# A change to a kernel

A Trainium2 kernel in raw Bass. Each change is traced through the code before it is run; then its result is given, and at the end why.

## The inputs

From the reference program:

~~~python
D_MODEL = 1024
BATCH = 1
SEQ = 256
DEPTH = 1
HEAD_DIM = 64
N_Q_HEADS = 8
N_KV_HEADS = 2
Q_PER_KV = N_Q_HEADS // N_KV_HEADS
ATTN_WIDTH = N_Q_HEADS * HEAD_DIM
KV_WIDTH = N_KV_HEADS * HEAD_DIM
WINDOW = 128
ATTN_BLOCK = WINDOW
ROPE_THETA = 10000.0
CONV_WIDTH = D_MODEL - ATTN_WIDTH
CONV_K = 3
IN_PROJ_WIDTH = ATTN_WIDTH + 2 * KV_WIDTH + 3 * CONV_WIDTH
SPLITS = (ATTN_WIDTH, ATTN_WIDTH + KV_WIDTH, ATTN_WIDTH + 2 * KV_WIDTH,
          ATTN_WIDTH + 2 * KV_WIDTH + CONV_WIDTH, ATTN_WIDTH + 2 * KV_WIDTH + 2 * CONV_WIDTH)
PEER_HEADS = 8
PEER_KEYS = 128
PEER_EXPERTS = PEER_KEYS * PEER_KEYS
PEER_TOPK = 16
PEER_QDIM = 256
PEER_HALF = PEER_QDIM // 2
PEER_CHUNK = 128
N_MOD = 6
EPS = 1e-6
NEG = -1e30
N_META = 16
S5_WIDTH = D_MODEL // 2
S5_GROUP = 16
S5_GROUPS = S5_WIDTH // S5_GROUP
S5_STATE = 64
DT_MIN = 1e-3
DT_MAX = 1e-1
M_HEADS = 4
M_DK = D_MODEL // 8
M_DV = D_MODEL // 4
M_QK_WIDTH = M_HEADS * M_DK
M_V_WIDTH = M_HEADS * M_DV
M_CHUNK = 64
def setup_inputs(seed=0):
    out = dict(first_inputs(seed))
    for name, value in second_inputs(seed + 1).items():
        if name != "x":
            out[name + "_2"] = value
    return out
def setup_inputs(seed=0):
    import zlib
    import numpy as np
    out = dict(_drawn_inputs(seed))
    spreads = {}
    factors = {'norm1_g': 6.857,
     'q_norm_g': 8.0,
     'k_norm_g': 8.0,
     'sinks': 64.0,
     'attn_out_g': 8.0,
     'conv_out_g': 8.0,
     'norm2_g': 8.0,
     'peer_wq': 3.906,
     'peer_subkeys': 3.933,
     'peer_u': 4.337,
     'peer_v': 3.873,
     'qk_conv_b_2': 8.0,
     's5_lambda_re_2': 64.0,
     's5_lambda_im_2': 58.248,
     's5_log_dt_2': 60.952,
     's5_b_re_2': 64.0,
     's5_b_im_2': 64.0,
     's5_c_re_2': 64.0,
     's5_c_im_2': 64.0,
     'm_norm_g_2': 7.803,
     'ln1_b_2': 2.681,
     'b_up_2': 4.607,
     'ln2_b_2': 2.759}
    for name, (base, spread) in spreads.items():
        noise = np.random.default_rng([zlib.crc32(name.encode()), seed]).standard_normal(out[name].shape)
        drawn = base * np.exp(spread * noise) if base else spread * noise
        out[name] = __import__('jax').numpy.asarray(drawn.astype(out[name].dtype))
    for name, factor in factors.items():
        out[name] = (out[name] * factor).astype(out[name].dtype)
    return out
~~~

## The kernel

This version passes the check below. Parts that the changes do not touch are left out, as marked.

~~~python
from contextlib import ExitStack
import math
import numpy as np
import concourse.bass as bass
from concourse import mybir
ALU = mybir.AluOpType
ACT = mybir.ActivationFunctionType
F32 = mybir.dt.float32
U32 = mybir.dt.uint32
I32 = mybir.dt.int32
X = mybir.AxisListType.X
P = 128
D = 1024
KD = D // P
SEQ = 256
TT = SEQ // P
META = 16
LEN = META + SEQ
HD = 64
NQ, NKV = 8, 2
QPK = NQ // NKV
AW = NQ * HD
QKW = (NQ + NKV) * HD
CW = D - AW
CT = CW // P
THETA = 10000.0
EPS = 1e-6
LN_EPS = 1e-5
NEG = -1e30
HEADS, KEYS, TOPK = 8, 128, 16
HP = 2 * HEADS
S5G, S5H, S5P = 32, 16, 64
SI = S5G * S5P // P
MH, DK, DV = 4, 128, 256
FF = 4 * D
ALPHA = 2.0 ** 0.25
LOWEST = -3.0e38
TWO_PI = 2.0 * math.pi
C1 = 6.28125
C2 = float(np.float32(np.round((TWO_PI - C1) * 2.0 ** 22) / 2.0 ** 22))
C3 = TWO_PI - C1 - C2
PI_IN = 3.1415925
RING = 3
CHUNK = 4096
GW = 12
STEPS = 8
NR = 6
ACC = 4
ROUTE = 2 * TOPK
EXPERTS = HEADS * TOPK
SUM_BANK = 2
WQ_AT = {4: 8, 6: 9, 8: 10, 10: 11, 20: 12, 24: 13, 28: 14, 32: 15}
SCORE_AT = {12: 2, 34: 3}
PACK = [("c", KD), ("conv_w", 3 * CT), ("conv_g", CT), ("b_uqk", 12), ("qk_w", 32), ("qk_b", 8),
        ("lam_re", SI), ("lam_im", SI), ("s5_d", 4), ("b_up", FF // P)]
PACK_AT, PACK_W = {}, 0
for _name, _w in PACK:
    PACK_AT[_name] = (PACK_W, PACK_W + _w)
    PACK_W += _w
U0, Q0, K0, V0, O0, IF0, GS0, GM0 = 0, 512, 1024, 1536, 2560, 3584, 3592, 4616
def plan():
    chunks, groups = [], []
    def add(name, w, c, n, k0=0, kt=KD, gs=()):
        chunks.append((name, w, k0, kt, c, n))
        groups.append(list(gs))
    def ada(lo, hi):
        for i in range(lo, hi):
            add("ada", "ada_w", 512 * i, 512, gs=[("ada", i)])
    ada(0, 4)
    add("in1", "w_in", 0, 512, gs=[("q1", t) for t in range(TT)])
    add("in1", "w_in", 512, 256, gs=[("kv1", t) for t in range(TT)])
    for j, nm in enumerate(("cb", "cc", "cu")):
        add("in1", "w_in", 768 + 512 * j, 512, gs=[(nm, m) for m in range(4)])
    ada(4, 12)
    for n in range(2):
        add("out1", "w_out", 512 * n, 512, gs=[("out1", TT * n + t) for t in range(TT)])
    for n in range(4):
        add("wq", "peer_wq", 512 * n, 512, gs=[("wq", 4 * n + m) for m in range(4)])
    by_tile = [(nm + str(t), m) for t in range(TT) for nm in ("u", "q2", "k2") for m in range(4)]
    for nm, c in (("u", U0), ("q2", Q0), ("k2", K0)):
        add("in2", "w_in_2", c, 512, gs=by_tile if nm == "k2" else [])
    for n in range(2):
        add("in2", "w_in_2", V0 + 512 * n, 512, gs=[("v2", 3 * n + t) for t in range(3)])
    for nm, c in (("o2", O0), ("gs", GS0), ("gm", GM0)):
        for n in range(2):
            add("in2", "w_in_2", c + 512 * n, 512, gs=[(nm, TT * n + t) for t in range(TT)])
    for n in range(2):
        add("glu", "s5_w_glu_2", D * n, D, kt=4, gs=[("glu", 4 * n + i) for i in range(4)])
    for n in range(2):
        add("mo", "m_w_out_2", 512 * n, 512, gs=[("mo", TT * n + t) for t in range(TT)])
# ... lines 91 to 97 left out
CHUNKS, GROUPS = plan()
LAST_USE = {i: gs[-1] for i, gs in enumerate(GROUPS) if gs}
LAST_WQ = max(i for i, c in enumerate(CHUNKS) if c[0] == "wq")
for _i, _nm in enumerate(("u1", "q21", "k21")):
    LAST_USE[LAST_WQ + 1 + _i] = (_nm, 3)
NARROW = {("wq", _i): (0, 1) for _i in range(8, HP)}
for _i in range(4):
    NARROW.update({("u0", _i): (6, 7), ("q20", _i): (6, 7), ("k20", _i): (0, 1)})
GROUP_BANK, GROUP_USE = {}, {}
# ... lines 107 to 116 left out
def build(nc, T, out):
    with ExitStack() as ctx:
        def sb(name, shape, dt=F32):
            return ctx.enter_context(nc.sbuf_tensor(name, shape, dt))
        def sem(name):
            return ctx.enter_context(nc.semaphore(name))
        def over(ap, axis, n):
            ap = ap.unsqueeze(axis)
            shape = list(ap.shape)
            shape[axis] = n
            return ap.broadcast_to(shape)
        ring = sb("weight_ring", [P, RING, CHUNK])
        xres = sb("xres", [P, TT, D])
        featT = sb("featT", [P, KD, LEN])
        hbuf = sb("hbuf", [P, TT, D])
        modr = sb("modr", [P, 6 * D])
        wk = sb("work", [P, 8704])
        G = sb("gathered", [P, GW * D])
# ... lines 135 to 140 left out
        iota_t = sb("iota_t", [P, LEN])
        iota16 = sb("iota16", [P, TOPK])
        zeros = sb("zeros", [P, P])
        rope_t = sb("rope_t", [P, 4, TT, HD // 2])
        inv_freq = sb("inv_freq", [P, HD // 2])
        uT = sb("uT", [P, 4, LEN])
        expert_idx = sb("expert_idx", [P, 2, ROUTE], U32)
        expert_gate = sb("expert_gate", [P, 2, ROUTE])
        bn = sb("bn", [P, TT, 2, 6])
        mv = sb("mean_var", [P, TT + 1, 2])
        dots = sb("dots", [P, TOPK])
        gel = sb("gel", [P, TOPK])
        wgt = sb("wgt", [P, TOPK])
        st = sb("stats", [P, 96])
        pos_i = sb("pos_i", [P, TT], I32)
# ... lines 156 to 161 left out
        psum = ctx.enter_context(nc.psum_tensor("psum", [P, 8, 512], F32))
        def pk(name):
            a, b = PACK_AT[name]
            return pack[:, a:b]
# ... lines 166 to 168 left out
        S = G[:, 3840:4864].rearrange("p (j k) -> p j k", j=QPK)
# ... lines 170 to 183 left out
        qpT = wk[:, 0:4096].rearrange("p (a t) -> p a t", a=HP)
        skT = wk[:, 4096:6144].rearrange("p (a k) -> p a k", a=HP)
        rt = wk[:, 6144:8704]
        cand = rt[:, 512:1024].rearrange("p (h n) -> p h n", h=2)
        onehot = rt[:, 1024:1536]
        vals = rt[:, 1536:1600].rearrange("p (a k) -> p a k", a=4)
        ids_u = rt[:, 1600:1664].bitcast(U32).rearrange("p (a k) -> p a k", a=4)
        ids_f = rt[:, 1664:1728].rearrange("p (h s k) -> p h s k", s=2, k=TOPK)
        top = rt[:, 1728:1760].rearrange("p (h k) -> p h k", h=2)
        pos_u = rt[:, 1760:1792].bitcast(U32).rearrange("p (h k) -> p h k", h=2)
        ab_u = rt[:, 1792:1856].bitcast(U32).rearrange("p (s n) -> p s n", s=2)
        ab_f = rt[:, 1856:1920].rearrange("p (s n) -> p s n", s=2)
        pick = rt[:, 1920:1984].rearrange("p (s n) -> p s n", s=2)
        rsm = rt[:, 1984:1988]
        sc = wk[:, 0:4096].rearrange("p (b t a k) -> p b t a k", b=4, t=TT, a=4)
        rows = G[:, :].rearrange("p (s n) -> p s n", s=NR)
        diag = modr[:, 0:D].rearrange("p (s n) -> p s n", s=8)
        peer_out = modr[:, D:2 * D]
        ln0_g, ln0_b = vec[:, 0:D], vec[:, D:2 * D]
        xmeta = wk[0:META, 4096:5120]
        bc_raw = wk[:, 5120:6144].rearrange("p (s i h) -> p s i h", s=4, i=SI)
        bb = wk[:, 6144:7168].rearrange("p (s i h) -> p s i h", s=4, i=SI)
        bd = wk[:, 7168:8192].rearrange("p (s n) -> p s n", s=2)
        s5c = wk[:, 8192:8448].rearrange("p (s i) -> p s i", s=16)
        s5k = wk[:, 8448:8464].bitcast(I32)
        turn_b = [mask[:, :, :].rearrange("p b (i n) -> p (b i) n", n=16),
                  rope_t[:, :, :, :].rearrange("p a t (i n) -> p (a t i) n", n=16)]
        turn_ang_a = wk[:, 0:544].rearrange("p (s i n) -> p s i n", s=2, i=SI)
        turn_ang_b = wk[:, 544:1056].rearrange("p (s i n) -> p s i n", s=2, i=SI)
        turn_k = wk[:, 1056:1328].bitcast(I32).rearrange("p (i n) -> p i n", i=SI)
        turn_kf = wk[:, 1328:1600].rearrange("p (i n) -> p i n", i=SI)
# ... lines 215 to 226 left out
        row_b = G[0:MH, 11392:12208].rearrange("p (s n) -> p s n", s=3)
        QW = 4 * LEN
        s5t = [wk[:, QW * i:QW * (i + 1)].rearrange("p (i n) -> p i n", i=4) for i in range(8)]
        PT = wk[:, 0:3072].rearrange("p (b h n) -> p b h n", b=3, h=MH)
        hm = wk[:, 3072:5120].rearrange("p (t n) -> p t n", t=TT)
        tmp2 = wk[:, 5120:7168].rearrange("p (t n) -> p t n", t=TT)
        ffT = wk[:, 0:8192].rearrange("p (k n) -> p k n", k=FF // P)
        m_norm, ln1_g, ln1_b = vec[:, 0:D], vec[:, D:2 * D], vec[:, 2 * D:3 * D]
        ln2_g, ln2_b = modr[:, 0:D], modr[:, D:2 * D]
        fin = G[:, 0:2048].rearrange("p (t n) -> p t n", t=TT)
        ring_full = [sem(f"ring_full{i}") for i in range(RING)]
        bank_full = [sem(f"bank_full{i}") for i in range(8)]
        bank_free = [sem(f"bank_free{i}") for i in range(8)]
        turned = sem("turned")
        turn_read = sem("turn_read")
        row_full = [sem(f"row_full{i}") for i in range(NR)]
        slot_free = [sem(f"slot_free{i}") for i in range(NR)]
        S_ = {}
        def flag(name):
            if name not in S_:
                S_[name] = sem(name)
            return S_[name]
        def group_wait(eng, name, i):
            g = (name, i)
            eng.wait_ge(bank_full[GROUP_BANK[g]], GROUP_USE[g] + 1)
        def bank_of(name, i):
            return psum[:, GROUP_BANK[(name, i)], :]
        def read_out(ins, name, i):
            ins.then_inc(bank_free[GROUP_BANK[(name, i)]], 1)
        block = ctx.enter_context(nc.Block())
        ss, sd, rs = (st[:, 2 * i:2 * i + 2] for i in range(3))
        qss, qrs = st[:, 12:32], st[:, 32:52]
# ... lines 259 to 280 left out
        turns += [("if", c, 0) for c in range(2)] + [("bd", c, 0) for c in range(2)]
        turns += [("ga", 0, 0), ("den", 0, 0)]
        for nm in ("hm", "mix", "hb"):
            turns += [(nm, t, q) for t in range(TT) for q in range(2)]
        turn_no = {u: n for n, u in enumerate(turns)}
        def turn_bank(*u):
            return psum[:, 4 + turn_no[u] % 2, :]
        def turn_wait(eng, *u):
            eng.wait_ge(turned, turn_no[u] + 1)
        def turn_read_wait(eng, *u):
            eng.wait_ge(turn_read, turn_no[u] + 1)
        def read_wait(eng, name, i):
            g = (name, i)
            eng.wait_ge(bank_free[GROUP_BANK[g]], GROUP_USE[g] + 1)
        def summed_wait(eng, t):
            e = EXPERTS * (t + 1) - 1
            eng.wait_ge(slot_free[e % NR], e // NR + 1)
        def tile_range(t):
            return (0 if t == 0 else META + P), META + (t + 1) * P
        def rowvec(name, lo, hi):
            return T[name][lo:hi].partition_broadcast(P)
        @block.sync
        def _(sp):
            for c, (_, w, k0, kt, col, n) in enumerate(CHUNKS):
                if c >= RING:
                    if c - RING in LAST_USE:
                        group_wait(sp, *LAST_USE[c - RING])
                    else:
                        sp.wait_ge(flag("down_used"), c - RING - (len(CHUNKS) - 8) + 1)
                dst = ring[:, c % RING, 0:kt * n].rearrange("p (k n) -> p k n", k=kt)
                src = T[w].rearrange("(k p) n -> p k n", p=P)[:, k0:k0 + kt, col:col + n]
                sp.dma_start(dst, src).then_inc(ring_full[c % RING], 16)
                if c == LAST_WQ + RING:
# ... lines 314 to 331 left out
        def _(pool):
# ... lines 333 to 337 left out
            pool.iota(iota_t[:, :], [[1, LEN]], base=0, channel_multiplier=0,
                      allow_small_or_imprecise_dtypes=True)
            pool.iota(iota16[:, :], [[1, TOPK]], base=0, channel_multiplier=0,
                      allow_small_or_imprecise_dtypes=True)
            for j in range(HD // 2):
                pool.memset(inv_freq[:, j:j + 1], float(np.float32(THETA) ** np.float32(-2.0 * j / HD)))
            pool.drain()
            pool.affine_select(out=ident[:, :], in_=ident[:, :], compare_op=ALU.not_equal, fill=1.0,
                               base=0, pattern=[[-1, P]], channel_multiplier=1)
            pool.affine_select(out=mask[:, 0, :], in_=mask[:, 0, :], compare_op=ALU.is_gt, fill=NEG,
                               base=0, pattern=[[1, P]], channel_multiplier=-1)
            pool.affine_select(out=mask[:, 1, :], in_=mask[:, 1, :], compare_op=ALU.is_ge, fill=NEG,
                               base=0, pattern=[[-1, P]], channel_multiplier=1)
            pool.affine_select(out=causal[:, :], in_=causal[:, :], compare_op=ALU.is_ge, fill=0.0,
                               base=0, pattern=[[1, P]], channel_multiplier=-1)
            pool.memset(eps_c, EPS)
            pool.memset(ln_eps_c, LN_EPS)
            pool.drain().then_inc(flag("consts"), 1)
            for e in range(TT * EXPERTS):
                r, k, slot = e // ROUTE, e % ROUTE, e % NR
                if k == 0:
                    pool.wait_ge(flag("idx_ready"), r + 1)
                if e >= NR:
                    pool.wait_ge(slot_free[slot], e // NR)
                pool.indirect_dma_start(
                    rows[:, slot, :], None, T["peer_uv"],
                    bass.IndirectOffsetOnAxis(ap=expert_idx[:, r % 2, k:k + 1], axis=0),
                ).then_inc(row_full[slot], 16)
            for t in range(3):
                for n in range(2):
                    read_wait(pool, "v2", 3 * n + t)
            pool.wait_ge(flag("in_bias2"), 64)
            pool.tensor_tensor(vtok[0:META, 0, :], vtok[0:META, 0, :], vec[0:META, 0:D], ALU.add)
            pool.tensor_tensor(vtok[:, 1:3, :], vtok[:, 1:3, :], over(vec[:, 0:D], 1, TT),
                               ALU.add).then_inc(flag("v_ready"), 1)
            for i, (nm, dst) in enumerate((("o2", otok), ("gs", gs), ("gm", gm))):
                for j in range(2 * TT):
                    read_wait(pool, nm, j)
                pool.tensor_tensor(dst, dst, over(vec[:, D * (i + 1):D * (i + 2)], 1, TT),
                                   ALU.add).then_inc(flag("gate_biased"), 1)
            pool.drain()
            pool.dma_start(m_norm, rowvec("m_norm_g_2", 0, D)).then_inc(flag("in_ln1"), 16)
            pool.dma_start(ln1_g, rowvec("ln1_g_2", 0, D)).then_inc(flag("in_ln1"), 16)
# ... lines 381 to 385 left out
        def _(pe):
            used = [0]
            def begin_turn(*u):
                if turn_no[u] >= 2:
                    pe.wait_ge(turn_read, turn_no[u] - 1)
                return turn_bank(*u)
            def transpose_tile(name, t, src, rows_=P, ready=None):
                for q in range(2):
                    bank = begin_turn(name, t, q)
                    if ready and q == 0:
                        pe.wait_ge(*ready)
                    for j in range(4):
                        k = 4 * q + j
                        last = pe.transpose(bank[:, j * rows_:(j + 1) * rows_],
                                            src[:, k * P:(k + 1) * P], ident[0:rows_, 0:rows_])
                    last.then_inc(turned, 1)
            def next_chunk():
                c = used[0]
                used[0] += 1
                pe.wait_ge(ring_full[c % RING], 16 * (c // RING + 1))
                kt, n = CHUNKS[c][3], CHUNKS[c][5]
                return ring[:, c % RING, 0:kt * n].rearrange("p (k n) -> p k n", k=kt)
            def group(name, i, lhs, rhs, kt, m, n):
                bank, use = GROUP_BANK[(name, i)], GROUP_USE[(name, i)]
                if use:
                    pe.wait_ge(bank_free[bank], use)
                for k in range(kt):
                    last = pe.matmul(psum[0:m, bank, 0:n], lhs(k), rhs(k),
                                     start=(k == 0), stop=(k == kt - 1))
                last.then_inc(bank_full[bank], 1)
            def by_token(name, i, t, w, src, n=512, col=0, kt=KD, base=0, m=P):
                group(name, i, lambda k: src[:, k, base + t * P:base + t * P + m],
                      lambda k: w[:, k, col:col + n], kt, m, n)
            def by_feature(name, i, w, m, lo, hi):
                group(name, i, lambda k: w[:, k, m * P:(m + 1) * P], lambda k: featT[:, k, lo:hi],
                      KD, P, hi - lo)
            def ada(i):
                w = next_chunk()
                group("ada", i, lambda k: crep[:, k, :], lambda k: w[:, k, :], KD, P, 512)
            pe.wait_ge(flag("crep_ready"), 1)
            pe.wait_ge(flag("consts"), 1)
            for i in range(4):
                ada(i)
            def tile_by_tile(name, src, ready, products, turn=None, before=None):
                w = {}
                units = 1 if turn else 2
                def tile(t):
                    if turn:
                        turn(t)
                    else:
                        transpose_tile(name, t, src[:, t, :], ready=(flag(ready), t + 1))
# ... lines 437 to 448 left out
            def two_chunks(nm):
                return [(nm, lambda t: t, 512), (nm, lambda t: TT + t, 512)]
            def first_chunk(name, ready, nm):
                w = next_chunk()
                transpose_tile(name, 0, hbuf[:, 0, :], ready=(flag(ready), 1))
                turn_read_wait(pe, name, 0, 1)
                for t in range(TT):
                    lo, hi = t * P, (t + 1) * P
                    for m in range(4):
# ... lines 458 to 463 left out
                        if t == 0 and m == 2:
                            transpose_tile(name, 1, hbuf[:, 1, :], ready=(flag(ready), 2))
                        if t:
                            last.then_inc(bank_full[bank], 1)
                    if t == 0:
                        turn_read_wait(pe, name, 1, 1)
            tile_by_tile("h1", hbuf, "h1_ready", [("q1", lambda t: t, 512), ("kv1", lambda t: t, 256)])
            for nm in ("cb", "cc", "cu"):
                w = next_chunk()
# ... lines 473 to 523 left out
            def turn_attention(t):
                bank = begin_turn("m", t, 0)
                pe.wait_ge(flag("attn_normed"), t + 1)
                for j in range(4):
                    last = pe.transpose(bank[:, j * P:(j + 1) * P], attn[:, t, j * P:(j + 1) * P],
                                        ident[:, :])
                last.then_inc(turned, 1)
            tile_by_tile("m", None, None, two_chunks("out1"), turn=turn_attention,
                         before="conv_merged")
            def score_step(b):
                for a in range(4 * b, 4 * b + 4):
                    read_wait(pe, "wq", a)
                for t in range(TT):
                    bank = begin_turn("sc", t, b)
                    for j in range(4):
                        last = pe.matmul(bank[:, j * KEYS:(j + 1) * KEYS],
                                         qpT[:, 4 * b + j, t * P:(t + 1) * P], skT[:, 4 * b + j, :],
                                         start=True, stop=True)
                    last.then_inc(turned, 1)
            first_chunk("h2", "h2_ready", "wq")
            pe.wait_ge(flag("in_sk"), 16)
            score_step(0)
            w = next_chunk()
            for m in range(4):
                by_feature("wq", 4 + m, w, m, 0, SEQ)
            score_step(1)
            def sum_expert(e):
                slot = e % NR
                pe.wait_ge(flag("diag_full"), e + 1)
                for half in range(2):
                    mm = pe.matmul(psum[:, SUM_BANK + half, :], diag[:, e % 8, :],
                                   rows[:, slot, D + 512 * half:D + 512 * (half + 1)],
                                   start=(e % EXPERTS == 0), stop=(e % EXPERTS == EXPERTS - 1))
                    mm.then_inc((flag("diag_free"), slot_free[slot])[half], 1)
            in2_chunks = {}
            def tile_columns(nm, t):
                if t == 0:
                    in2_chunks[nm] = next_chunk()
                lo, hi = tile_range(t)
                for m in range(4):
                    by_feature(nm + str(t), m, in2_chunks[nm], m, lo, hi)
            for m in range(4, 8):
                read_wait(pe, "wq", m)
            wq_w = {}
            for e in range(EXPERTS):
                sum_expert(e)
                if e in WQ_AT:
                    a = WQ_AT[e]
                    if a % 4 == 0:
# ... lines 573 to 576 left out
            pe.wait_ge(flag("sum_read"), 1)
            for e in range(EXPERTS):
                sum_expert(EXPERTS + e)
                if e == 40:
                    transpose_tile("meta", 0, xmeta, rows_=META, ready=(flag("meta_ready"), 1))
                    transpose_tile("h0", 0, hbuf[:, 0, :], ready=(flag("h0_ready"), 1))
                    turn_read_wait(pe, "h0", 0, 1)
                if e == 44:
# ... lines 585 to 593 left out
            tile_columns("k2", 0)
            transpose_tile("h0", 1, hbuf[:, 1, :], ready=(flag("h0_ready"), 2))
            turn_read_wait(pe, "h0", 1, 1)
            for nm in ("u", "q2", "k2"):
# ... lines 598 to 625 left out
            def s5_out(q):
                pe.wait_ge(flag("state_ready"), q + 1)
                for i in range(4):
                    for c in range(2):
                        last = pe.matmul(psum[32 * i:32 * i + 32, 6, 0:SEQ], cd[:, c, 4 * q + i, :],
                                         s5t[4 + c][:, i, META:LEN], start=(c == 0), stop=(c == 1))
                last.then_inc(flag("y_full"), 1)
# ... lines 633 to 662 left out
            def glu(z, n, w):
                for t in range(TT):
                    by_token("glu", 4 * z + 2 * n + t, t, w, gyT, col=512 * n, kt=4)
            pe.wait_ge(flag("gy_ready"), 4)
            w = next_chunk()
# ... lines 668 to 687 left out
            def key_tiles(t):
                return [(b, META if b == 0 else P) for b in range(t + 2)]
# ... lines 690 to 722 left out
            for n in range(8):
                w = next_chunk()
                pe.wait_ge(flag("ff_ready"), n + 1)
                for t in range(TT):
                    for half in range(2):
                        for k in range(4):
                            last = pe.matmul(psum[:, 4 + 2 * t + half, :],
                                             ffT[:, 4 * n + k, t * P:(t + 1) * P],
                                             w[:, k, 512 * half:512 * (half + 1)],
                                             start=(n == 0 and k == 0), stop=(n == 7 and k == 3))
                    if n == 7 and t == 0:
# ... lines 734 to 736 left out
        def _(act):
            def load(dst, src, name):
                act.dma_start(dst, src).then_inc(flag(name), 16)
# ... lines 740 to 749 left out
            def root(dst, src, n, eps, name):
                act.activation(dst, src, ACT.Sqrt, scale=1.0 / n, bias=eps).then_inc(flag(name), 1)
            def row_root(src, t, scratch, n, name):
                act.activation(scratch, src, ACT.Square, accum_out=ss[:, t:t + 1])
                act.drain()
                root(sd[:, t:t + 1], ss[:, t:t + 1], n, eps_c, name)
                act.drain()
# ... lines 757 to 761 left out
            act.activation(rope_t[:, 0:2, :, :], rope_t[:, 0:2, :, :], ACT.Sin).then_inc(
                flag("rope_tab"), 1)
            def read_turn(dst, src, *u, func=None, **kw):
                turn_wait(act, *u)
                ins = act.activation(dst, src, func, **kw) if func else act.copy(dst, src)
                ins.then_inc(turn_read, 1)
            def to_features(name, t, lo, width=P):
                for q in range(2):
                    src = turn_bank(name, t, q)[:, 0:4 * width].rearrange("p (j n) -> p j n", j=4)
                    read_turn(featT[:, 4 * q:4 * q + 4, lo:lo + width], src, name, t, q)
            def read_group(dst, name, i, n=512, m=P, func=None, **kw):
                group_wait(act, name, i)
                src = bank_of(name, i)[0:m, 0:n]
                ins = act.activation(dst, src, func, **kw) if func else act.copy(dst, src)
                read_out(ins, name, i)
# ... lines 777 to 801 left out
            def read_attention(t):
                src = turn_bank("m", t, 0).rearrange("p (j n) -> p j n", j=4)
                read_turn(featT[:, 0:4, t * P:(t + 1) * P], src, "m", t, 0)
# ... lines 805 to 824 left out
            def read_scores(b):
                turn_wait(act, "sc", TT - 1, b)
                for t in range(TT):
                    src = turn_bank("sc", t, b).rearrange("p (a k) -> p a k", a=4)
                    read_turn(sc[:, b, t, :, :], src, "sc", t, b)
            def softmax_exp(r):
                act.wait_ge(flag("top_shifted"), r + 1)
                act.activation(top, top, ACT.Exp).then_inc(flag("top_exp"), 1)
# ... lines 833 to 838 left out
            def turn_tables():
                act.wait_ge(flag("turn_args"), 1)
                act.activation(turn_a, turn_ang_a, ACT.Sin)
                act.activation(turn_b[0], turn_ang_b[:, 0, :, :], ACT.Sin)
                act.activation(turn_b[1], turn_ang_b[:, 1, :, :], ACT.Sin).then_inc(flag("turn_tab"), 1)
            def weigh_expert(e):
                r, k, col = e // ROUTE, e % ROUTE, e % TOPK
                act.wait_ge(flag("dot_ready"), e + 1)
                act.activation(gel[:, col:col + 1], dots[:, col:col + 1], ACT.Gelu_apprx_tanh)
                act.drain()
                if k == 0:
                    act.wait_ge(flag("gate_ready"), r + 1)
                act.activation(wgt[:, col:col + 1], gel[:, col:col + 1], ACT.Copy,
                               scale=expert_gate[:, r % 2, k:k + 1])
                act.drain()
                if e >= 8:
                    act.wait_ge(flag("diag_free"), e - 7)
                act.activation(diag[:, e % 8, :], ident[:, :], ACT.Copy,
                               scale=wgt[:, col:col + 1]).then_inc(flag("diag_full"), 1)
            def ln_root(t, name, rows_=P, at=None):
                act.wait_ge(flag(name + "_var"), t + 1)
                at = t if at is None else at
                act.activation(sd[0:rows_, t:t + 1], mv[0:rows_, at, 1:2], ACT.Sqrt,
                               bias=ln_eps_c[0:rows_, :]).then_inc(flag(name + "_sd"), 1)
            def read_columns(nm, t, m):
                lo, hi = tile_range(t)
                if nm == "u":
                    dst = uT[:, m, lo:hi]
                else:
                    dst = qk_in[:, (0 if nm == "q2" else 4) + m, 3 + lo:3 + hi]
                at = 4 * ("u", "q2", "k2").index(nm) + m
                group_wait(act, nm + str(t), m)
                read_out(act.activation(dst, bank_of(nm + str(t), m)[:, 0:hi - lo], ACT.Identity,
                                        bias=pk("b_uqk")[:, at:at + 1]), nm + str(t), m)
            for e in range(EXPERTS):
                weigh_expert(e)
                if e - 1 in WQ_AT:
                    a = WQ_AT[e - 1]
                    read_group(qpT[:, a, :], "wq", a, n=SEQ)
                if e - 1 in SCORE_AT:
                    read_scores(SCORE_AT[e - 1])
                if e % ROUTE == 12:
                    softmax_exp(e // ROUTE + 1)
            for e in range(EXPERTS):
                weigh_expert(EXPERTS + e)
                if e == 26:
                    act.wait_ge(flag("me_var"), 1)
# ... lines 886 to 893 left out
                if e in (61, 63, 65, 67):
                    read_columns("q2", 0, (e - 61) // 2)
                if e % ROUTE == 12 and e < 3 * ROUTE:
                    softmax_exp(4 + e // ROUTE + 1)
                if e == 76:
                    act.wait_ge(flag("in_dt"), 16)
# ... lines 900 to 923 left out
            def s5_read(q):
                if q:
                    act.wait_ge(flag("state_ready"), q)
                for i in range(4):
                    for c in range(2):
                        act.wait_ge(flag("bu_full"), 8 * q + 2 * i + c + 1)
                        act.copy(s5t[6 + c][:, i, :], psum[:, 6 + c, 0:LEN]).then_inc(flag("bu_read"), 1)
            def gelu_y(q):
                act.wait_ge(flag("y_read"), q + 1)
                act.activation(gyT[:, q, :], gyT[:, q, :], ACT.Gelu_apprx_tanh).then_inc(
                    flag("gy_ready"), 1)
            def read_tokens(name, dst):
                for n in range(2):
                    for t in range(TT):
                        read_group(dst[:, t, 512 * n:512 * (n + 1)], name, TT * n + t)
# ... lines 939 to 975 left out
            def read_glu(z):
                for n in range(2):
                    for t in range(TT):
                        dst = (xres, tmp2)[z][:, t, 512 * n:512 * (n + 1)]
                        read_group(dst, "glu", 4 * z + 2 * n + t, func=(None, ACT.Sigmoid)[z])
            read_glu(0)
            read_turn(dens, turn_bank("den", 0, 0)[:, 0:2 * MH], "den", 0, 0)
# ... lines 983 to 1000 left out
        def _(dve):
            def tt(o, a, b, op):
                return dve.tensor_tensor(o, a, b, op)
            def ts(o, a, s1, s2=None, op0=ALU.mult, op1=None):
                if op1 is None:
                    return dve.tensor_scalar(o, a, s1, None, op0)
                return dve.tensor_scalar(o, a, s1, s2, op0, op1)
            def stt(o, a, s, b, op0=ALU.mult, op1=ALU.add):
                return dve.scalar_tensor_tensor(out=o, in0=a, scalar=s, in1=b, op0=op0, op1=op1)
            def reduced_rest(dst, k_f, quarter=0):
                stt(dst, k_f, -C2, dst)
                dve.drain()
                stt(dst, k_f, -C3, dst)
                dve.drain()
                ts(dst, dst, 0.5 * math.pi * quarter, PI_IN, ALU.add, ALU.min)
                dve.drain()
                return ts(dst, dst, -PI_IN, None, ALU.max)
            def reduce_angle(dst, ang, k_i, k_f, quarter=0):
                ts(k_i, ang, 1.0 / TWO_PI, 0.25 * quarter, ALU.mult, ALU.add)
                dve.drain()
                dve.tensor_copy(k_f, k_i)
                dve.drain()
                stt(dst, k_f, -C1, ang)
                dve.drain()
                return reduced_rest(dst, k_f, quarter)
            def inverse_root(name, t, rows_=P):
                dve.wait_ge(flag(name + "_sd"), t + 1)
                dve.reciprocal(rs[0:rows_, t:t + 1], sd[0:rows_, t:t + 1])
                dve.drain()
# ... lines 1030 to 1044 left out
            def add_mod(i):
                group_wait(dve, "ada", i)
                if i == 0:
                    dve.wait_ge(flag("in_mod"), 16)
                if i == 4:
                    dve.wait_ge(flag("in_mod2"), 16)
                sl = modr[:, 512 * i:512 * (i + 1)]
                read_out(tt(sl, sl, bank_of("ada", i), ALU.add), "ada", i)
# ... lines 1053 to 1062 left out
            def modulated(t, gain, shift, name):
                stt(hbuf[:, t, :], xres[:, t, :], rs[:, t:t + 1], gain, ALU.mult, ALU.mult)
                dve.drain()
                tt(hbuf[:, t, :], hbuf[:, t, :], shift, ALU.add).then_inc(flag(name), 1)
            for t in range(TT):
                modulated(t, A1, shift1, "h1_ready")
# ... lines 1069 to 1128 left out
            def merge_convolution():
                turn_read_wait(dve, "css", 0, 0)
                dve.reciprocal(css, css)
                dve.drain()
                for m in range(CT):
                    last = stt(featT[:, CT + m, 0:SEQ], cy[:, m, :], pk("conv_g")[:, m:m + 1], css,
                               ALU.mult, ALU.mult)
                last.then_inc(flag("conv_merged"), 1)
            def attention_norm(t):
                inverse_root("at", t)
                if t == 0:
                    dve.wait_ge(flag("in_vec2"), 32)
                stt(attn[:, t, :], attn[:, t, :], rs[:, t:t + 1], attn_g, ALU.mult,
                    ALU.mult).then_inc(flag("attn_normed"), 1)
# ... lines 1143 to 1197 left out
            def route_piece(r, i):
# ... lines 1199 to 1215 left out
                elif i == 5:
                    v4 = vals.rearrange("p (h s) k -> p h s k", s=2)
                    c4 = cand.rearrange("p h (a b) -> p h a b", a=TOPK)
                    tt(c4, over(v4[:, :, 0, :], 3, TOPK), over(v4[:, :, 1, :], 2, TOPK), ALU.add)
                    dve.tensor_copy(ids_f.rearrange("p h s k -> p (h s) k"), ids_u)
                elif i == 6:
# ... lines 1222 to 1236 left out
                elif i == 11:
                    tt(top, top, over(rsm[:, 0:2], 2, TOPK),
                       ALU.subtract).then_inc(flag("top_shifted"), 1)
                    pf = pos_u.rearrange("p h k -> p (h k)")
                    ts(ab_u[:, 0, :], pf, 4, None, ALU.logical_shift_right)
                    ts(ab_u[:, 1, :], pf, TOPK - 1, None, ALU.bitwise_and)
                elif i == 12:
                    dve.tensor_copy(ab_f, ab_u)
                elif i in (13, 16):
                    oh = onehot.rearrange("p (n a) -> p n a", a=TOPK)
                    tt(oh, over(ab_f[:, (i - 13) // 3, :], 2, TOPK), over(iota16[:, :], 1, ROUTE),
                       ALU.is_equal)
                elif i in (14, 17):
                    oh4 = onehot.rearrange("p (h j a) -> p h j a", h=2, a=TOPK)
                    tt(oh4, oh4, over(ids_f[:, :, (i - 14) // 3, :], 2, TOPK), ALU.mult)
                elif i in (15, 18):
                    oh = onehot.rearrange("p (n a) -> p n a", a=TOPK)
                    dve.tensor_reduce(pick[:, (i - 15) // 3, :], oh, X, ALU.add)
                elif i == 19:
                    stt(expert_idx[:, r % 2, :], pick[:, 0, :], float(KEYS),
                        pick[:, 1, :]).then_inc(flag("idx_ready"), 1)
                    dve.wait_ge(flag("top_exp"), r + 1)
                    dve.tensor_reduce(rsm[:, 2:4], top, X, ALU.add)
                elif i == 20:
                    dve.reciprocal(rsm[:, 2:4], rsm[:, 2:4])
                elif i == 21:
                    tt(expert_gate[:, r % 2, :].rearrange("p (h k) -> p h k", h=2), top,
                       over(rsm[:, 2:4], 2, TOPK), ALU.mult).then_inc(flag("gate_ready"), 1)
            ROUTE_PIECES = 22
            def dot_expert(e):
                slot, col, t = e % NR, e % TOPK, e // EXPERTS
                dve.wait_ge(row_full[slot], 16 * (e // NR + 1))
                dve.tensor_tensor_reduce(rows[:, slot, 0:D], rows[:, slot, 0:D], hbuf[:, t, :], 1.0,
                                         0.0, ALU.mult, ALU.add, dots[:, col:col + 1])
                dve.drain().then_inc(flag("dot_ready"), 1)
                r, k = e // ROUTE, e % ROUTE
                if r + 1 < STEPS and k < ROUTE_PIECES:
                    route_piece(r + 1, k)
            for i in range(ROUTE_PIECES):
                route_piece(0, i)
                dve.drain()
            def variance(src, t, name, rows_=P, at=None):
                at = t if at is None else at
                if src is not None:
                    for half in range(2):
                        dve.bn_stats(bn[0:rows_, t, half, :], src[:, 512 * half:512 * (half + 1)])
                dve.drain()
                dve.bn_aggr(mv[0:rows_, at, :], bn[0:rows_, t, :, :]).then_inc(flag(name + "_var"), 1)
            def normalise(dst, src, t, g, b, name, ready=None, rows_=P, at=None):
                at = t if at is None else at
                dve.drain()
                stt(dst, src, mv[0:rows_, at, 0:1], g, ALU.subtract, ALU.mult)
                inverse_root(name, t, rows_)
                last = stt(dst, dst, rs[0:rows_, t:t + 1], b)
                if ready:
                    last.then_inc(flag(ready), 1)
            def read_sum(t):
                summed_wait(dve, t)
                for half in range(2):
                    sl = slice(512 * half, 512 * (half + 1))
                    last = tt(peer_out[:, sl], psum[:, SUM_BANK + half, :], gate2[:, sl], ALU.mult)
                last.then_inc(flag("sum_read"), 1)
            def second_input(t):
                dve.drain()
                tt(xres[:, t, :], xres[:, t, :], peer_out, ALU.add)
                dve.drain()
                variance(xres[:, t, :], t, "l0")
                normalise(hbuf[:, t, :], xres[:, t, :], t, ln0_g, ln0_b, "l0", "h0_ready")
            def first_tile_input(i):
                if i == 0:
                    tt(xres[:, 0, :], xres[:, 0, :], peer_out, ALU.add)
                elif i == 1:
                    dve.wait_ge(flag("in_ln0"), 48)
                    for half in range(2):
                        dve.bn_stats(bn[0:META, 1, half, :], xmeta[:, 512 * half:512 * (half + 1)])
                elif i == 2:
                    for half in range(2):
                        dve.bn_stats(bn[:, 0, half, :], xres[:, 0, 512 * half:512 * (half + 1)])
                    dve.bn_aggr(mv[0:META, TT, :], bn[0:META, 1, :, :]).then_inc(flag("me_var"), 1)
                elif i == 3:
# ... lines 1317 to 1319 left out
                elif i == 5:
                    stt(hbuf[:, 0, :], xres[:, 0, :], mv[:, 0, 0:1], ln0_g, ALU.subtract, ALU.mult)
                elif i == 6:
                    dve.wait_ge(flag("me_sd"), 1)
# ... lines 1324 to 1328 left out
                elif i == 8:
                    stt(hbuf[:, 0, :], hbuf[:, 0, :], rs[:, 0:1], ln0_b).then_inc(flag("h0_ready"), 1)
            lre, lim = pk("lam_re"), pk("lam_im")
            def s5_arguments():
# ... lines 1333 to 1345 left out
            def s5_factors():
# ... lines 1347 to 1351 left out
                dve.drain()
                ts(lbr, lbr, -1.0, None, ALU.add)
                dve.drain()
                tt(ta, lbr, lre, ALU.mult)
# ... lines 1356 to 1383 left out
            def s5_matrices():
# ... lines 1385 to 1397 left out
                dve.drain().then_inc(flag("bd_ready"), 1)
            for e in range(EXPERTS):
                dot_expert(e)
            for e in range(EXPERTS):
                dot_expert(EXPERTS + e)
                if e == 1:
                    read_sum(0)
# ... lines 1405 to 1431 left out
                def prod(o, ca, cb):
                    tt(o.rearrange("p i (a b) -> p i a b", b=16), over(turn_a[:, ca, r, :], 3, 16),
                       over(turn_b[cb][:, r, :], 2, 17), ALU.mult)
# ... lines 1435 to 1470 left out
            def s5_y(q):
                dve.wait_ge(flag("y_full"), q + 1)
                stt(gyT[:, q, :], uT[:, q, META:LEN], pk("s5_d")[:, q:q + 1],
                    psum[:, 6, 0:SEQ]).then_inc(flag("y_read"), 1)
# ... lines 1475 to 1518 left out
            for p_ in parts:
                last = ts(p_, p_, 0.0, None, ALU.min)
            last.then_inc(flag("E_args"), 1)
            dve.wait_ge(flag("E_exp"), 1)
# ... lines 1523 to 1580 left out
            for t in range(TT):
# ... lines 1582 to 1588 left out
                dve.drain().then_inc(flag("mix_ready"), 1)
            def residual(src, t, half):
                sl = slice(512 * half, 512 * (half + 1))
                last = stt(xres[:, t, sl], hbuf[:, t, sl], ALPHA, src)
                dve.drain()
                dve.bn_stats(bn[:, t, half, :], xres[:, t, sl])
                return last
            for t in range(TT):
                for n in range(2):
                    i = TT * n + t
                    group_wait(dve, "wo", i)
                    read_out(residual(bank_of("wo", i), t, n), "wo", i)
                variance(None, t, "l1")
                normalise(hbuf[:, t, :], xres[:, t, :], t, ln1_g, ln1_b, "l1", "hb_ready")
            for n in range(8):
                read_wait(dve, "up", 4 * n + 3)
# ... lines 1605 to 1609 left out
            for t in range(TT):
                dve.wait_ge(*((flag("down_first"), 1) if t == 0 else (flag("down_used"), 8)))
                for half in range(2):
                    residual(psum[:, 4 + 2 * t + half, :], t, half)
                variance(None, t, "l2")
                normalise(fin[:, t, :], xres[:, t, :], t, ln2_g, ln2_b, "l2", "fin_ready")
def kernel(**inputs):
    import concourse.bacc as _bacc
    from concourse.bass_utils import run_bass_kernel_spmd as _run
    A = {n: np.ascontiguousarray(a) for n, a in inputs.items()}
    def cols(v, n):
        return v.reshape(n, P).T
    def state(a):
        return np.moveaxis(a.reshape((SI, P) + a.shape[2:]), 0, 1)
    b_in, w_in2 = A["b_in_2"].reshape(-1), A["w_in_2"][0]
    given = {
        "c": cols(A["c"].reshape(-1), KD),
        "conv_w": np.moveaxis(A["conv_w"][0].reshape(3, CT, P), 2, 0).reshape(P, -1),
        "conv_g": cols(A["conv_out_g"].reshape(-1), CT),
        "b_uqk": cols(b_in[U0:V0], 12),
        "qk_w": np.moveaxis(A["qk_conv_w_2"][0].reshape(4, 8, P), 2, 0).reshape(P, -1),
        "qk_b": cols(A["qk_conv_b_2"].reshape(-1), 8),
        "lam_re": state(A["s5_lambda_re_2"][0]),
        "lam_im": state(A["s5_lambda_im_2"][0]),
        "s5_d": cols(A["s5_d_2"].reshape(-1), 4),
        "b_up": cols(A["b_up_2"].reshape(-1), FF // P),
    }
    c_re, c_im = (np.swapaxes(A[n][0], 1, 2) for n in ("s5_c_re_2", "s5_c_im_2"))
    host = {
        "pack": np.concatenate([given[n] for n, _ in PACK], axis=1),
        "positions": A["positions"].reshape(TT, P).T,
        "x": A["x"].reshape(SEQ, D),
        "subkeys": np.moveaxis(A["peer_subkeys"][0].reshape(HP, KEYS, P), 2, 0),
        "w_if": np.moveaxis(w_in2[:, IF0:IF0 + 2 * MH].reshape(KD, P, 2 * MH), 1, 0),
        "b_if": b_in[IF0:IF0 + 2 * MH].reshape(2, MH).T,
        "log_dt": np.repeat(A["s5_log_dt_2"].reshape(SI, 2).T, S5P, axis=0),
        "s5_bc": np.stack([state(A["s5_b_re_2"][0]), state(A["s5_b_im_2"][0]), state(c_re),
                           state(c_im)], axis=1),
        "meta_tokens_2": A["meta_tokens_2"],
    }
    host["peer_uv"] = np.concatenate([A["peer_u"][0], A["peer_v"][0]], axis=1)
    for n in ("ada_w", "w_in", "w_out", "peer_wq", "w_in_2", "s5_w_glu_2",
              "m_w_out_2", "w_o_2", "w_up_2", "w_down_2"):
        host[n] = A[n][0]
    for n in ("ada_b", "norm1_g", "norm2_g", "q_norm_g", "k_norm_g", "sinks", "attn_out_g", "b_in_2",
              "m_norm_g_2", "ln0_g_2", "ln0_b_2", "ln1_g_2", "ln1_b_2", "ln2_g_2", "ln2_b_2"):
        host[n] = A[n].reshape(-1)
    nc = _bacc.Bacc("TRN2", target_bir_lowering=False, num_devices=1)
    arrays, T = {}, {}
    for n, a in host.items():
        a = np.ascontiguousarray(a)
        arrays[f"in_{n}_dram"] = a
        T[n] = nc.dram_tensor(f"in_{n}_dram", a.shape, mybir.dt.from_np(a.dtype),
                              kind="ExternalInput").ap()
    out = nc.dram_tensor("out_0_dram", (SEQ, D), F32, kind="ExternalOutput").ap()
    build(nc, T, out)
    r = _run(nc, [arrays], core_ids=[0])
    return r.results[0]["out_0_dram"].reshape(1, SEQ, D)
~~~

## The check

Each version is built for the chip and then run in the instruction-level simulator with its race detector on. The run must end, and the outputs must be finite and agree with the reference within bounds. A version can fail by a data race, a semaphore race, a deadlock, NaN or inf, wrong values, a read of memory that it has not written, or a refusal by the build. The simulator fills memory that was never written with NaN and refuses most reads of bytes that still belong to an earlier tile. The race detector takes semaphore waits and drains, with what follows from them, as order. Queue order serves between TensorE's matmuls and transposes, except in the row-tile case below; on another engine it does not order a compute instruction's write after an earlier compute instruction's read, whatever the distance. It also counts as data races, when nothing orders them, two engines on one PSUM bank and 32-partition quadrant, reads included; two matmuls from different row tiles of one tiling mode into one bank and quadrant; and two Pool instructions in which different Q7 cores both read or both write the same 16 partitions, the cores being counted from each operand's start partition. A wait on an engine's compute instruction covers its earlier compute instructions. Most reads of SBUF or PSUM bytes last written under another tensor's name are refused, padding included.

## Change 1, to the kernel above

~~~diff
--- before.py
+++ after.py
@@ -44,7 +44,8 @@
 CHUNK = 4096
 GW = 12
 STEPS = 8
-NR = 6
+NU = 5
+NV = 7
 ACC = 4
 ROUTE = 2 * TOPK
 EXPERTS = HEADS * TOPK
@@ -196,7 +197,8 @@
         pick = rt[:, 1920:1984].rearrange("p (s n) -> p s n", s=2)
         rsm = rt[:, 1984:1988]
         sc = wk[:, 0:4096].rearrange("p (b t a k) -> p b t a k", b=4, t=TT, a=4)
-        rows = G[:, :].rearrange("p (s n) -> p s n", s=NR)
+        rows = G[:, :].rearrange("p (s n) -> p s n", s=NU + NV)
+        u_rows, v_rows = rows[:, 0:NU, :], rows[:, NU:NU + NV, :]
         diag = modr[:, 0:D].rearrange("p (s n) -> p s n", s=8)
         peer_out = modr[:, D:2 * D]
         ln0_g, ln0_b = vec[:, 0:D], vec[:, D:2 * D]
@@ -239,8 +241,9 @@
         bank_free = [sem(f"bank_free{i}") for i in range(8)]
         turned = sem("turned")
         turn_read = sem("turn_read")
-        row_full = [sem(f"row_full{i}") for i in range(NR)]
-        slot_free = [sem(f"slot_free{i}") for i in range(NR)]
+        u_full = [sem(f"u_full{i}") for i in range(NU)]
+        v_full = [sem(f"v_full{i}") for i in range(NV)]
+        v_free = [sem(f"v_free{i}") for i in range(NV)]
         S_ = {}
         def flag(name):
             if name not in S_:
@@ -294,7 +297,7 @@
             eng.wait_ge(bank_free[GROUP_BANK[g]], GROUP_USE[g] + 1)
         def summed_wait(eng, t):
             e = EXPERTS * (t + 1) - 1
-            eng.wait_ge(slot_free[e % NR], e // NR + 1)
+            eng.wait_ge(v_free[e % NV], e // NV + 1)
         def tile_range(t):
             return (0 if t == 0 else META + P), META + (t + 1) * P
         def rowvec(name, lo, hi):
@@ -353,16 +356,29 @@
             pool.memset(eps_c, EPS)
             pool.memset(ln_eps_c, LN_EPS)
             pool.drain().then_inc(flag("consts"), 1)
-            for e in range(TT * EXPERTS):
-                r, k, slot = e // ROUTE, e % ROUTE, e % NR
+            def gather_u(e):
+                r, k, slot = e // ROUTE, e % ROUTE, e % NU
                 if k == 0:
                     pool.wait_ge(flag("idx_ready"), r + 1)
-                if e >= NR:
-                    pool.wait_ge(slot_free[slot], e // NR)
+                if e >= NU:
+                    pool.wait_ge(flag("dot_ready"), e - NU + 1)
                 pool.indirect_dma_start(
-                    rows[:, slot, :], None, T["peer_uv"],
+                    u_rows[:, slot, :], None, T["peer_u"],
                     bass.IndirectOffsetOnAxis(ap=expert_idx[:, r % 2, k:k + 1], axis=0),
-                ).then_inc(row_full[slot], 16)
+                ).then_inc(u_full[slot], 16)
+            def gather_v(e):
+                r, k, slot = e // ROUTE, e % ROUTE, e % NV
+                if e >= NV:
+                    pool.wait_ge(v_free[slot], e // NV)
+                pool.indirect_dma_start(
+                    v_rows[:, slot, :], None, T["peer_v"],
+                    bass.IndirectOffsetOnAxis(ap=expert_idx[:, r % 2, k:k + 1], axis=0),
+                ).then_inc(v_full[slot], 16)
+            gather_u(0)
+            for e in range(TT * EXPERTS):
+                if e + 1 < TT * EXPERTS:
+                    gather_u(e + 1)
+                gather_v(e)
             for t in range(3):
                 for n in range(2):
                     read_wait(pool, "v2", 3 * n + t)
@@ -548,13 +564,14 @@
                 by_feature("wq", 4 + m, w, m, 0, SEQ)
             score_step(1)
             def sum_expert(e):
-                slot = e % NR
+                slot = e % NV
+                pe.wait_ge(v_full[slot], 16 * (e // NV + 1))
                 pe.wait_ge(flag("diag_full"), e + 1)
                 for half in range(2):
                     mm = pe.matmul(psum[:, SUM_BANK + half, :], diag[:, e % 8, :],
-                                   rows[:, slot, D + 512 * half:D + 512 * (half + 1)],
+                                   v_rows[:, slot, 512 * half:512 * (half + 1)],
                                    start=(e % EXPERTS == 0), stop=(e % EXPERTS == EXPERTS - 1))
-                    mm.then_inc((flag("diag_free"), slot_free[slot])[half], 1)
+                    mm.then_inc((flag("diag_free"), v_free[slot])[half], 1)
             in2_chunks = {}
             def tile_columns(nm, t):
                 if t == 0:
@@ -1264,9 +1281,9 @@
                        over(rsm[:, 2:4], 2, TOPK), ALU.mult).then_inc(flag("gate_ready"), 1)
             ROUTE_PIECES = 22
             def dot_expert(e):
-                slot, col, t = e % NR, e % TOPK, e // EXPERTS
-                dve.wait_ge(row_full[slot], 16 * (e // NR + 1))
-                dve.tensor_tensor_reduce(rows[:, slot, 0:D], rows[:, slot, 0:D], hbuf[:, t, :], 1.0,
+                slot, col, t = e % NU, e % TOPK, e // EXPERTS
+                dve.wait_ge(u_full[slot], 16 * (e // NU + 1))
+                dve.tensor_tensor_reduce(u_rows[:, slot, :], u_rows[:, slot, :], hbuf[:, t, :], 1.0,
                                          0.0, ALU.mult, ALU.add, dots[:, col:col + 1])
                 dve.drain().then_inc(flag("dot_ready"), 1)
                 r, k = e // ROUTE, e % ROUTE
@@ -1647,8 +1664,7 @@
                            state(c_im)], axis=1),
         "meta_tokens_2": A["meta_tokens_2"],
     }
-    host["peer_uv"] = np.concatenate([A["peer_u"][0], A["peer_v"][0]], axis=1)
-    for n in ("ada_w", "w_in", "w_out", "peer_wq", "w_in_2", "s5_w_glu_2",
+    for n in ("ada_w", "w_in", "w_out", "peer_wq", "peer_u", "peer_v", "w_in_2", "s5_w_glu_2",
               "m_w_out_2", "w_o_2", "w_up_2", "w_down_2"):
         host[n] = A[n][0]
     for n in ("ada_b", "norm1_g", "norm2_g", "q_norm_g", "k_norm_g", "sinks", "attn_out_g", "b_in_2",
~~~

### Trace

1. Hunks in order.
- Constants: `NR = 6` becomes `NU = 5`, `NV = 7`.
- `rows` becomes 12 slots of 1024 floats, with `u_rows` as slots 0-4 and `v_rows` as slots 5-11.
- Semaphores: `row_full` and `slot_free` become `u_full[5]`, `v_full[7]`, `v_free[7]`.
- `summed_wait` now waits on `v_free`.
- Pool: one gather of `peer_uv` per expert becomes `gather_u(e+1)` then `gather_v(e)`, primed by `gather_u(0)`.
- `sum_expert`: adds a wait on `v_full`, takes rhs from `v_rows`, and half 1 increments `v_free`.
- `dot_expert`: waits on `u_full` and works in `u_rows`.
- Host: `peer_u` and `peer_v` are passed separately.

2. Shapes. `G` is `[P, GW * D]` with GW = 12, so 12288 floats; NU + NV = 12 gives 1024 per slot. A gathered row of `peer_u` or `peer_v` has 1024 floats. The rhs slice `512 * half:512 * (half + 1)` stays within 1024. The old total of 6 x 2048 is the same, so no space is added. Both names are built through `host[n] = A[n][0]`, and each is an external input. Bounds are fine.

3. Counts. `u_full[slot]` gets 16 per gather; `dot_expert(e)` waits for `16 * (e // NU + 1)`: e = 0 wants 16, e = 5 wants 32 on slot 0, e = 255 wants 832 on slot 0, its 52nd gather. `v_full` at e = 7 wants 32 on slot 0; at e = 255, slot 3 wants 592 = 16 x 37. `summed_wait(0)` uses e = 127: slot 1, count 19; experts 1, 8, ..., 127 number 19. `summed_wait(1)` uses slot 3, count 37. These agree.

4. Can two DMAs share a semaphore in flight? `gather_u(e)` waits `dot_ready >= e - NU + 1`, hence dot(e-5), which itself waited for that slot's full count. `gather_v(e)` waits `v_free[slot] >= e // NV`, hence both halves of sum(e-7), after PE's wait on `v_full`. One transfer per slot semaphore is in flight, as the Trainium skill's DMA page asks. No semaphore race here, and slot reuse is ordered.

5. Can the new Pool order deadlock? The order is u0, u1, v0, u2, v1, u3, v2. So `gather_u(e)` follows `gather_v(e-2)`. `gather_u(32)` waits `idx_ready >= 2`, incremented in piece 19, inside dot(19), whose u row needs only dot(14) and v17, which needs sum(10). Piece 19 also waits for `top_exp`, given after weigh(12), which needs sum(4) half 0 and so v4. All of these come before u32. v31 waits behind u32, but dot(19) does not need v31. No cycle follows from the printed lines.

6. Is `expert_idx` overwritten while V gathers still read it? Piece 19 in dot(32r+19) rewrites the buffer of round r-1, last read by `gather_v(32r-1)`. dot(32r+19) waits for its u gather, issued after v(32r+17) and its wait for sum(32r+10). PE had by then waited for every `v_full` through expert 32r+10, which covers 32r-1. Closed by `pe.wait_ge(v_full[slot], ...)`.

7. What backpressure does dot(e) now carry? Formerly gather(e) waited for `slot_free` of e-6, incremented by half 1 of sum(e-6). Now u(e) is behind v(e-2), whose wait is for v(e-9)'s slot. Hence dot(e) implies both halves of sum(e-9), and no more.
- `dots` has 16 columns: sum(e-9) follows `diag_full` of e-9, so the Gelu read of e-16 is done. Closed.
- `expert_gate` rewritten at 32r+21: sum(32r+12) is done, so the scale reads of round r-1 are done. Closed.

8. Does `diag` with 8 slots still hold? ACT writes `diag[:, e % 8, :]` after `act.wait_ge(flag("diag_free"), e - 7)`. The increment is `mm.then_inc((flag("diag_free"), v_free[slot])[half], 1)`: half 0 gives `diag_free`, half 1 gives `v_free`. So `diag_free >= e - 7` proves half 0 of sum(e-8). Half 1 of sum(e-8) also reads the same `diag` slot, and it is a later PE instruction, so the wait does not cover it.

9. What ordered that half 1 before? weigh(e) waits `dot_ready >= e + 1`; dot(e) waited for a gather that required sum(e-6) half 1, later than sum(e-8) half 1. Now, by step 7, the same path reaches only sum(e-9). Expert e-8 falls exactly in the gap.

10. Do other ACT waits on PE close it? For e = 8: ACT's `read_group` after weigh(5) waits for the wq product tied to `WQ_AT[4]`, whose trigger sits after sum(4), so early trips may be covered; lines 573-576 are left out. Taking every such product at its trigger, reads at 5, 7, 9, 11 and the score read at 13 cover sums to 12, so writes through e = 20. weigh(21) writes `diag` slot 5, read by half 1 of sum(13); it has `diag_free >= 14` (sum(13) half 0) and dot(21), which gives sum(12). The wq read for trigger 20 comes after weigh(21). Nothing orders the pair.

11. A trip free of those extras: the last triggers in the first tile are wq at 32 and score at 34, with the score read after weigh(35). It covers sums to 34, hence writes to e = 42. At e = 60, ACT writes slot 4; `diag_free >= 53` gives sum(52) half 0; u60 follows v58, which waited `v_free[2] >= 8`, giving sum(51). Half 1 of sum(52) still reads slot 4. The routing waits (`top_exp`, `gate_ready`, `idx_ready`) add no PE completion. Also, `act.drain()` orders only ACT itself.

12. Remaining places. The in-place `dot_expert` product touches only `u_rows`, so PE's V reads do not meet it. `dve.drain().then_inc(flag("dot_ready"), 1)` makes reuse by Pool safe. Later users of `G` waiting on the last sum also have every dot behind them through `diag_full`.

13. Weighing: bounds, counts, slot reuse, index buffer and deadlock all close. The `diag` write of expert e against the half 1 matmul of expert e-8 is left without an ordering path on many trips, whatever the timing. The forecast is a data race in SBUF on `diag`, between ACT and PE.

Verdict before the run: it fails with a data race (chance of passing: 5 in 100).

### Result

The version failed with a data race.

~~~text
RaceCondition: Single-core race (core 0)
WRITE(modr) without proper synchronization with prior op READ(modr) which is PE instruction #554, but this WRITE is only synchronized with PE instructions through #553.
Prior Instruction I-3021 :  PE Matmult out=[dt.float32@psum_set+1536:[[4096, 128], [1, 512]]] in=[dt.float32@gathered_set+11776:[[12288, 128], [1, 512]], dt.float32@modr_set+640:[[6144, 128], [1, 128]]] start_tensor_calc=False stop_tensor_calc=False tile_size=(128, 128) tile_position=(0, 0)  update:S[v_free6]++1
Current Instruction I-5662 : ACT Activation wait:S[diag_free]>=14 out=[dt.float32@modr_set+640:[[6144, 128], [1, 128]]] in=[dt.float32@ident_set:[[128, 128], [1, 128]], 0, dt.float32@wgt_set+5:[[16, 128], [1, 1]], 0] func=ActivationFunctionType.Copy  update:S[diag_full]++1
~~~

## Trying a fix

Step 10 found this pair: `modr_set+640` is `diag` slot 5, `wgt_set+5` expert 21, `diag_free>=14` sum(13) half 0 (#553), `gathered_set+11776` with `v_free6` its half 1 (#554). ACT must wait for half 1's own increment; swapping the increments would expose `v_rows` instead.

~~~diff
--- before.py
+++ after.py
@@ -870,5 +870,5 @@
                 act.drain()
                 if e >= 8:
-                    act.wait_ge(flag("diag_free"), e - 7)
+                    act.wait_ge(v_free[(e - 8) % NV], (e - 8) // NV + 1)
                 act.activation(diag[:, e % 8, :], ident[:, :], ACT.Copy,
                                scale=wgt[:, col:col + 1]).then_inc(flag("diag_full"), 1)
~~~

For e = 21 the new wait is `v_free[6] >= 2`, half 1 of sum(13), and half 0 precedes it on PE. Later increments of that semaphore follow the counted ones in PE order, so no semaphore race should arise. sum(e-8) needs no later `diag` write, so no new cycle appears. `diag_free` merely stays uncounted. The remaining risk is a later fault hidden by the first, likely in left-out lines that relied on the old gather order. Chance of passing: 88 in 100.

The patched version passed the check.

The run confirms that the wait on `v_free` removes the reported race and that no other fault stops the check; the patched version was not run on a chip. The patch cures the fault and keeps the split rings whole; it gives up only the early `diag` overwrite beside half 1. "ACT must wait for half 1's own increment" is too strong: `diag_free` at `e - 6`, from the next expert's half 0, also covers it. No printed line now waits for `diag_free`.

## Why change 1 failed

The rule comes from the check: a wait on a PE compute instruction covers that one and earlier ones, not a later one. The first kernel has the same early signal on half 0. There each `dot_expert(e)` from e = 6 on needed a gather that waited for `slot_free` from half 1 of expert e-6, and that wait covered the late read.

On a chip (not run), the Trainium skill's overview calls unsynchronised access to the same memory a real hazard. ACT can overwrite the diagonal before half 1 has read it, giving wrong sums in columns 512-1023. Whether it happens depends on timing.

The trace in hindsight. Steps 8 and 9 decided it and hold for the reported trip: the release sits one matmul early, and the cover that hid this is lost. Step 7's "and no more" is too strong: after dot(129) DVE runs `read_sum(0)`, which waits for sum(127), so dot(130) to dot(135) reach beyond sum(e-9). For those six trips the gap of step 9 is closed; e = 21 is not one of them. Step 10 named the reported pair. It placed the wq products at their triggers although lines 573-576 are left out; the message, which names the write of e = 21, agrees with that. The result settles the doubt over early trips at e = 21; the e = 60 pair of step 11 was not reported. The pass of the patched version bears out the forecast that the rest closes, as far as the check sees.

To carry over. When a gather ring is split or resized, check for each buffer shared by two engines whether its release is signalled by the last reader or a later compute instruction or drain of that reader's engine, or whether the old ring's wait was what covered a signal given too early.
